# A change to a kernel

A Trainium2 kernel in raw Bass. Each change is traced through the code before it is run; then its result is given, and at the end why.

## The inputs

From the reference program:

~~~python
D_MODEL = 1024
BATCH = 1
SEQ = 512
DEPTH = 2
GRID_W = 64
EPS = 1e-6
A_HEADS = 8
A_KV_HEADS = 2
A_HEAD_DIM = 64
A_GROUP = A_HEADS // A_KV_HEADS
A_BLOCK = 128
ROPE_THETA = 10000.0
ROPE_FREQS = A_HEAD_DIM // 4
DN_HEADS = 8
DN_DK = 64
DN_DV = 64
DN_CONV_W = 5
DN_CHUNK = 64
D_FF = 2816
FFN_CONV_W = 3
N_BRANCH = 2
A_Q = A_HEADS * A_HEAD_DIM
A_KV = A_KV_HEADS * A_HEAD_DIM
DN_QK = DN_HEADS * DN_DK
DN_V = DN_HEADS * DN_DV
SPLIT_SIZES = (A_Q, A_KV, A_KV, DN_QK, DN_QK, DN_V, 2 * DN_HEADS, 2 * DN_HEADS, DN_V, N_BRANCH * D_MODEL)
N_IN = A_Q + 2 * A_KV + 2 * DN_QK + 2 * DN_V + 4 * DN_HEADS + N_BRANCH * D_MODEL
N_MEM = 256
HEAD_DIM = 128
RET_HEADS = D_MODEL // (2 * HEAD_DIM)
RET_DK = HEAD_DIM
RET_DV = HEAD_DIM
RET_CHUNK = 128
ROPE_BASE = 10000.0
HG_HEADS = D_MODEL // (2 * HEAD_DIM)
HG_DK = HEAD_DIM
HG_DV = HEAD_DIM
HG_CHUNK = 64
F_FLOOR = 1e-6
DSA_HEADS = D_MODEL // HEAD_DIM
DSA_HD = HEAD_DIM
DSA_BRANCHES = ((128, 1), (512, 4), (2048, 16))
def setup_inputs(seed=0):
    out = dict(first_inputs(seed))
    for name, value in second_inputs(seed + 1).items():
        if name != "x":
            out[name + "_2"] = value
    return out
def setup_inputs(seed=0):
    import zlib
    import numpy as np
    out = dict(_drawn_inputs(seed))
    spreads = {}
    factors = {'q_norm_g': 8.0,
     'k_norm_g': 8.0,
     'ev_ret_norm_g_2': 7.442,
     'ev_hg_norm_g_2': 7.356,
     'od_q_norm_g_2': 8.0,
     'od_k_norm_g_2': 8.0,
     'xa_norm_g_2': 8.0,
     'xa_mem_norm_g_2': 8.0,
     'xa_q_norm_g_2': 8.0,
     'xa_k_norm_g_2': 8.0,
     'ffn_conv_b_2': 8.0}
    for name, (base, spread) in spreads.items():
        noise = np.random.default_rng([zlib.crc32(name.encode()), seed]).standard_normal(out[name].shape)
        drawn = base * np.exp(spread * noise) if base else spread * noise
        out[name] = jnp.asarray(drawn.astype(out[name].dtype))
    for name, factor in factors.items():
        out[name] = (out[name] * factor).astype(out[name].dtype)
    return out
~~~

## The kernel

This version passes the check below. Parts that the changes do not touch are left out, as marked.

~~~python
from contextlib import ExitStack, contextmanager
import numpy as np
import concourse.bass as bass
from concourse import mybir
P = 128
D_MODEL, SEQ, DEPTH = 1024, 512, 2
KB = D_MODEL // P
NCH = SEQ // P
EPS = 1e-6
A_HEADS, A_KV, A_HD = 8, 2, 64
DN_HEADS, DN_D, DN_CONV_W = 8, 64, 5
D_FF = 2816
# ... lines 13 to 43 left out
def build(nc, w_k8, w_k12, w_k10, xT, memT, par, cst, even, odd, outT, scratch, gate_rows, x_rows):
# ... lines 45 to 48 left out
    with ctx:
# ... lines 50 to 62 left out
        ACT_HI, ACT_LO, H_LO2, H_HI = views(("ACT_HI", 12 * SEQ), ("ACT_LO", 12 * SEQ), ("H_LO2", KB * SEQ),
# ... lines 64 to 79 left out
        FACTORS = sb("FACTORS", [P, SEQ])
# ... lines 81 to 87 left out
        PSUM = ctx.enter_context(nc.psum_tensor("PSUM", [P, 8 * SEQ], F))
# ... lines 89 to 110 left out
        h_hi, h_split = sem("h_hi"), sem("h_split")
# ... lines 112 to 119 left out
        normed, rot_done, qk_ready, factors_ready = sem("normed"), sem("rot_done"), sem("qk_ready"), sem("factors_ready")
# ... lines 121 to 136 left out
        class Need:
            def __init__(self):
                self.seen, self.turn, self.per = {}, None, {}
            def __call__(self, s, n=1):
                k = s.name
                self.seen[k] = self.seen.get(k, 0) + n
                if self.turn is None:
                    return self.seen[k]
                if k not in self.per:
                    raise AssertionError(f"{k} is not counted in this loop")
                return self.turn * self.per[k] + self.seen[k]
            skip = __call__
            @contextmanager
            def loop(self, eng, count, per):
                self.per = {s.name: n for s, n in per.items()}
                start = {k: self.seen.get(k, 0) for k in self.per}
# ... lines 153 to 156 left out
                moved = {k: self.seen.get(k, 0) - start[k] for k in self.per}
                assert moved == self.per, (moved, self.per)
                for k, n in self.per.items():
                    self.seen[k] = start[k] + n * count
                self.per = {}
        taken = {}
        def banks_taken(eng, need, stage):
            for b in range(4):
                eng.wait_ge(bank_free[b], taken[stage][b])
                need.seen[bank_free[b].name] = taken[stage][b]
        need_sp, need_pe, need_act, need_dve, need_pool = (Need() for _ in range(5))
        slot_free = [None] * SLOTS
        def gemm_sp(sp, src, first, slabs, width, halves=False, after=None, begin=None, skipped=0):
            turns, rest = slabs // SLOTS, slabs % SLOTS
            bank = [2 * (s % 2) + 1 if halves else s for s in range(SLOTS)]
            per = 2 if halves else 1
            before = [need_sp.seen.get(bank_full[bank[s]].name, 0) + (s // 2 if halves else 0) for s in range(SLOTS)]
# ... lines 174 to 196 left out
        def gates_sp(sp, first, l):
            base = [need_sp.seen[bank_full[b].name] for b in range(2)]
# ... lines 199 to 221 left out
                slot_free[s] = (bank_full[s % 2], base[s % 2] + (GATES - SLOTS + s) // 2 + 1)
            for b in range(2):
                need_sp.skip(bank_full[b], GATES // 2)
        def split_weights(pool, slabs, width=KB, first=None):
            need = need_pool
            def turn(count, first=None):
                for s in range(count):
                    if first is not None:
                        first(s)
                    raw, hi, lo = (t[s][:, 0:width * P] for t in (SLAB, W_HI, W_LO))
                    value = pool.to_reg(need(slab_in[s], 16))
                    apart(pool)
                    pool.wait_ge(slab_in[s], value)
                    nc.gpsimd.tensor_scalar(hi, raw, 1.0, 0.0, MUL, ADD).then_inc(pool_step, 1)
                    pool.wait_ge(pool_step, need(pool_step))
                    nc.gpsimd.tensor_tensor(lo, raw, hi.bitcast(F), SUB).then_inc(slab_split[s], 1)
            if first is not None:
                turn(SLOTS, first)
                slabs -= SLOTS
            with need.loop(pool, slabs // SLOTS, {slab_in[s]: 16 for s in range(SLOTS)} | {pool_step: SLOTS}):
                turn(SLOTS)
            turn(slabs % SLOTS)
# ... lines 244 to 250 stand in the diff
                return [(s, 2 * (s % 2), 0, kb // 2), (s, 2 * (s % 2) + 1, kb // 2, kb)] if halves else [(s, s, 0, kb)]
            def opening():
                hi, lo = rhs
                def high(s, k, w, first=False):
                    mm(BANK[s][:, 0:n], tl(w[s], k), hi(k), start=first, stop=False)
                for s in range(2):
                    pe.wait_ge(bank_free[s], need(bank_free[s]))
                    if s == 0:
                        pe.wait_ge(pool_step, 1)
                    else:
                        pe.wait_ge(slab_split[s], need(slab_split[s]))
                    for k in range(kb):
                        pe.wait_ge(h_hi, k + 1)
                        high(s, k, W_HI, k == 0)
                    if s == 0:
                        pe.wait_ge(slab_split[s], need(slab_split[s]))
                    for k in range(kb):
                        high(s, k, W_LO)
                for s in range(2):
                    for k in range(kb):
                        pe.wait_ge(ready, base + k + 1)
                        last = mm(BANK[s][:, 0:n], tl(W_HI[s], k), lo(k), start=False, stop=k == kb - 1)
# ... lines 273 to 276 left out
                for s in range(2, SLOTS):
                    pe.wait_ge(slab_split[s], need(slab_split[s]))
                    pe.wait_ge(bank_free[s], need(bank_free[s]))
                    for k in range(kb):
                        if s == 2 and k == 2:
                            model_rows_pe(pe)
                        high(s, k, W_HI, k == 0)
                        mm(BANK[s][:, 0:n], tl(W_HI[s], k), lo(k), start=False, stop=False)
                        last = mm(BANK[s][:, 0:n], tl(W_LO[s], k), hi(k), start=False, stop=k == kb - 1)
                    last.then_inc(bank_full[s], 1)
                for s in range(SLOTS):
                    need.skip(slab_in[s], 16)
            def staggered():
                head = [(s, 2 * s, 0, kb // 2) if halves else (s, s, 0, kb - 2) for s in range(2)]
                tail = [(s, 2 * s + 1, kb // 2, kb) if halves else (s, s, kb - 2, kb) for s in range(2)]
                return head + tail
            def turn(count, between=None, norm=False, late=False):
                order = (staggered() if late else []) + [part for s in range(2 if late else 0, count) for part in parts_of(s)]
                for s, b, k0, k1 in order:
                    first = 0 if not halves or b % 2 == 0 else kb // 2
                    if k0 == 0:
                        pe.wait_ge(slab_split[s], need(slab_split[s]))
# ... lines 299 to 304 stand in the diff
                        w_hi, w_lo = (t[s][:, k * P:(k + 1) * P] for t in (W_HI, W_LO))
                        if s == 0 and callable(ready):
                            pe.wait_ge(*ready(k))
                        elif s == 0 and ready is not None:
                            pe.wait_ge(ready, base + k + 1)
                        if s == 0 and norm and k == kb - 1:
                            model_sums_pe(pe)
                        mm(out, w_hi, rhs[0](k), start=k == first, stop=False)
                        mm(out, w_hi, rhs[1](k), start=False, stop=False)
                        last = mm(out, w_lo, rhs[0](k), start=False, stop=k == final - 1)
                    if k1 == final:
                        last.then_inc(bank_full[b], 1)
                    if k1 == kb:
                        if s == 1 and norm:
                            model_rows_pe(pe)
                        if between is not None:
                            between(s)
            per = {bank_free[b]: 2 if halves else 1 for b in range(4)} | {slab_in[s]: 16 for s in range(SLOTS)} | \
                {slab_split[s]: 1 for s in range(SLOTS)}
            whole = slabs // SLOTS
            if between is not None:
                for first in range(0, whole * SLOTS, SLOTS):
                    turn(SLOTS, lambda s: between(first + s), norm and first == 0)
            else:
                if late == "opening":
                    opening()
                    whole -= 1
                elif norm or late or whole == 1:
                    turn(SLOTS, norm=norm, late=late)
# ... lines 334 to 337 left out
                turn(slabs % SLOTS)
            if ready is not None and not callable(ready):
                need.skip(ready, kb)
# ... lines 341 to 346 left out
        def banks_idle(pe, stage):
            taken[stage] = [need_pe.seen[bank_free[b].name] + 1 for b in range(4)]
# ... lines 349 to 352 left out
        def skip_banks(need, turns, banks=(0, 1, 2, 3), n=1):
# ... lines 354 to 373 left out
        def model_act(act, gain, hi, stage=None):
            need = need_act
            added = need.seen.get(squares_added.name, 0)
            if stage is not None:
                nc.scalar.activation(STAT[:, 56:57], eps_col(1.0), ACT.Sqrt)
            for k in range(KB):
                if stage is None and k % 2 == 0:
                    act.wait_ge(gate_in[k // 2], 16)
                if stage is not None:
                    b = k % 4
                    act.wait_ge(bank_free[b], taken[stage][b] - (k < 4))
                    need.seen[bank_free[b].name] = taken[stage][b]
# ... lines 386 to 402 left out
        def model_sums_pe(pe):
# ... lines 404 to 406 left out
            squares_at[len(squares_at)] = need.seen.get(sq_done.name, 0)
# ... lines 408 to 416 left out
        def h_lo_dve(dve, k, lo, hi, x=None):
            dve.wait_ge(h_hi, need_dve(h_hi))
            nc.vector.tensor_tensor(lo(k), x(k) if x else blk(H, k), hi(k).bitcast(F), SUB).then_inc(h_split, 1)
        def model_dve(dve, gain, hi, lo, add=True):
            need = need_dve
            seen = squares_at[norms_seen[0]]
            norms_seen[0] += 1
            def add_square(k):
                dve.wait_ge(sq_done, seen + k)
# ... lines 426 to 428 left out
            for k in range(KB):
# ... lines 430 to 436 left out
                nc.vector.scalar_tensor_tensor(lo(k), xb, G(gain, k), hi(k).bitcast(F), MUL, SUB).then_inc(h_split, 1)
# ... lines 438 to 457 left out
        def tile_of(t):
            return lambda k: blk(t, k)
        SQS = [WORK[:, s * 1024:(s + 1) * 1024] for s in range(2)]
        ROOT = WORK[0:64, 2048:2048 + SEQ]
        def norm_blocks(first, heads, ones, eps, scale=1.0, gain=None, per=1, n=SEQ, src=None, sqs=None, root=None, ready=None,
                        by_head=False, tile=None):
            return dict(first=first, heads=heads, ones=ones, eps=eps, scale=scale, gain=gain, per=per, n=n, src=src,
                        sqs=sqs or SQS, root=ROOT if root is None else root, ready=ready, by_head=by_head, tile=tile)
        def norm_square(c, h, j):
            return c["src"](h) if c["src"] else norm_tile(c, h, j)
        def norm_plan(specs):
            return [(c, i, h) for i, c in enumerate(specs) for h in range(c["heads"])]
        def norm_width(c):
            return 2 if c["ones"] == "half" else 1
        def norm_rows(specs):
            return max(c["heads"] * norm_width(c) for c in specs)
# ... lines 474 to 477 left out
            at = CST["pick2" if w == 2 else "pick1"][0] + (64 - w) - (32 * i + h * w)
            return CONST[:, at:at + 64]
        def rstd_col(specs, i, row, t):
            w = norm_rows(specs)
            return RSTD[:, (t * 2 + i) * w + row:(t * 2 + i) * w + row + 1]
        def norms_act(act, *specs, between=None):
            need = need_act
            between = between or (lambda b: None)
            plan = norm_plan(specs)
            done = need.seen.get(ss_done.name, 0)
            for b, (c, i, h) in enumerate(plan):
                n = c["n"]
                between(b)
                if b >= 2:
                    act.wait_ge(ss_done, done + b - 1)
                for j in range(c["per"]):
                    last = nc.scalar.activation(c["sqs"][b % 2][:, j * n:(j + 1) * n], norm_square(c, h, j), ACT.Square)
                last.then_inc(sq_done, 1)
            between(len(plan))
            act.wait_ge(ss_done, need(ss_done, len(plan)))
            for i, c in enumerate(specs):
                last = nc.scalar.activation(c["root"][32 * i:32 * i + 32, :], BANK[4][32 * i:32 * i + 32, :], ACT.Sqrt, scale=c["scale"],
# ... lines 500 to 506 stand in the diff
            between("first")
            if seed is not None:
                mm(BANK[4][0:64, :], C("ident")[0:64, 0:64], seed, start=True, stop=False, skip_group_check=True)
            for b, (c, i, h) in enumerate(plan):
                n = c["n"]
                between(("square", b))
                pe.wait_ge(sq_done, need(sq_done))
                for j in range(c["per"]):
                    last = mm(BANK[4][0:64, 0:n], norm_pick(c, i, h), c["sqs"][b % 2][:, j * n:(j + 1) * n], start=b == 0 and j == 0 and seed is None,
                              stop=b == len(plan) - 1 and j == c["per"] - 1, skip_group_check=True)
                last.then_inc(ss_done, 1)
            between("sums")
            pe.wait_ge(root_done, need(root_done))
            for t in range(NCH):
                last = mm(BANK[2][:, t * 64:(t + 1) * 64], specs[0]["root"][:, t * P:(t + 1) * P], C("ident")[0:64, 0:64], start=True, stop=True)
            last.then_inc(turned, 1)
            between("turned")
            pe.wait_ge(rstd_ready, need(rstd_ready))
            before = need.seen.get(normed.name, 0)
            for b, (c, i, h) in enumerate(plan):
                if b >= 2:
                    pe.wait_ge(normed, before + b - 1)
                w = norm_width(c)
                rows = P // w
                for t in range(c["n"] // P):
                    for hh in range(w):
# ... lines 533 to 539 stand in the diff
            w = norm_rows(specs)
            dve.wait_ge(turned, need(turned))
            nc.vector.reciprocal(RSTD[:, 0:8 * w].rearrange("p (t i r) -> p t i r", t=NCH, i=2),
                                 BANK[2][:, 0:256].rearrange("p (t i r) -> p t i r", t=NCH, i=2)[:, :, :, 0:w]).then_inc(rstd_ready, 1)
            for b, (c, i, h) in enumerate(plan):
                n = c["n"]
                dve.wait_ge(gain_psum, need(gain_psum))
                if c["ready"]:
                    dve.wait_ge(*c["ready"](h))
                for j in range(c["per"]):
                    x = norm_tile(c, h, j)
                    if c["gain"] is None:
                        last = nc.vector.tensor_tensor(x, x, BANK[gains[b % 2]][:, 0:n], MUL)
                    else:
                        last = nc.vector.scalar_tensor_tensor(x, x, G(c["gain"], h if c["by_head"] else j), BANK[gains[b % 2]][:, 0:n], MUL, MUL)
                last.then_inc(normed, 1)
                if b and between is not None:
                    between(b - 1)
            dve.wait_ge(normed, need(normed, len(plan)))
        def norms_done(act):
            act.wait_ge(normed, need_act.seen[normed.name])
        PROB = [WORK[:, t * SEQ:(t + 1) * SEQ] for t in range(2)]
# ... lines 562 to 688 left out
        def w_in_pe(pe):
            gemm_pe(pe, W_IN_SLABS, h_parts(H_LO2), ready=h_split, norm=True, late="opening" if delta_l[0] == 0 else False)
# ... lines 691 to 736 left out
        def grid_act(act):
# ... lines 738 to 741 left out
            def between(b):
# ... lines 743 to 746 left out
            norms_act(act, *grid_norms(delta_l[0]), between=between)
# ... lines 748 to 774 left out
        def grid_pe(pe):
# ... lines 776 to 818 left out
            def between(place):
# ... lines 820 to 825 left out
            norms_pe(pe, *grid_norms(l), gains=GRID_GAINS, between=between)
# ... lines 827 to 850 left out
            for b in range(2):
                pe.wait_ge(bank_free[b], need.seen[bank_free[b].name] + 1)
        def grid_dve(dve, l):
            need = need_dve
            banks_taken(dve, need, f"grid{l}")
            norms_dve(dve, *grid_norms(l), gains=GRID_GAINS)
# ... lines 857 to 1047 left out
        QUERY_ROWS = FACTORS[0:64, :]
        def y_norm(l):
            return norm_blocks(6, PAIRS, "half", 64 * EPS, 1.0 / DN_D, src=lambda p: BANK[p][:], ready=lambda p: nth("oz", p + 1),
                               sqs=[DX[:, 0:SEQ], DX[:, SEQ:]], root=VTOK[0:64, :])
# ... lines 1052 to 1067 left out
        def delta_act(act):
# ... lines 1069 to 1120 left out
            nc.scalar.activation(QUERY_ROWS, BANK[0][0:64, :], ACT.Copy, scale=DN_D * DN_D * EPS).then_inc(dn["square_roots"], 1)
# ... lines 1122 to 1178 left out
            norms_act(act, y_norm(l))
        def delta_pe(pe):
# ... lines 1181 to 1254 left out
            for p in range(PAIRS):
                last = mm(BANK[0][0:64, :], norm_pick(y_norm(l), 0, p), QUERY_SQ[p], start=p == 0, stop=p == PAIRS - 1)
# ... lines 1257 to 1325 left out
            for g in range(2):
# ... lines 1327 to 1329 left out
                for step in range(NCH):
                    order = [(c, p, d, step if d == 0 else NCH - 1 - step) for c, p, d in chains]
                    if step:
                        for c, p, d, n in order:
                            pe.wait_ge(*nth("s", 12 * g + 4 * (step - 1) + c + 1))
                            mm(BANK[4 + c][:, 0:P], tl(A(10 + p), n), ST_[c], start=True, stop=True).then_inc(dn["ks"], 1)
                        for c, p, d, n in order:
                            mm(tl(BANK[p], n), ST_[c], tl(qdec(p, d), n), start=False, stop=False, skip_group_check=True)
                    for c, p, d, n in order:
                        if step:
                            pe.wait_ge(*nth("r", 12 * g + 4 * (step - 1) + c + 1))
                        elif g:
                            pe.wait_ge(*nth("vz", 16 * (g - 1) + 12 + c + 1))
                        rhs = RR_[c] if step else tl(A(14 + p), n)
                        for hh in range(2):
                            last = mm(BANK[4 + c][:, P + hh * 64:P + hh * 64 + 64], tl(mat(p, d), hh * NCH + n), rhs[:, hh * 64:hh * 64 + 64],
                                      start=True, stop=True)
                        last.then_inc(dn["vn"], 1)
                    for c, p, d, n in order:
                        pe.wait_ge(*nth("vz", 16 * g + 4 * step + c + 1))
                        if step < NCH - 1:
                            mm(BANK[4 + c][:, 2 * P:3 * P], tl(kdec(p, d), n), VN_[c], start=True, stop=True).then_inc(dn["su"], 1)
                    for c, p, d, n in order:
                        for hh in range(2):
# ... lines 1354 to 1360 stand in the diff
                dve.wait_ge(*nth("tok_psum", p + 1))
                by_row = KEY_NORM.rearrange("p (n h) -> p n h", n=NCH)[:, :, 2 * p:2 * p + 2].unsqueeze(3).broadcast_to([P, NCH, 2, 64])
                nc.vector.tensor_tensor(A(14 + p).rearrange("p (n h c) -> p n h c", n=NCH, h=2),
                                        BANK[5 + 2 * (p % 2)].rearrange("p (n h c) -> p n h c", n=NCH, h=2), by_row, MUL
                                        ).then_inc(dn["vtok"], 1)
            def picks(p):
                for hh in range(2):
                    last = nc.vector.tensor_scalar(pick_buffer(p, 1, hh), BASE, half_rows(1, 2 * p + hh), None, MUL)
                last.then_inc(dn["pick_v"], 1)
            values(0)
            dve.wait_ge(*nth("rows", 1))
            picks(0)
            picks(1)
            values(1)
            picks(2)
            picks(3)
            values(2)
            values(3)
            for p in range(PAIRS):
                dve.wait_ge(*nth("kk", p + 1))
                for d in range(2):
                    dve.wait_ge(*nth("scaled", 2 * p + d + 1))
# ... lines 1383 to 1450 left out
            norms_dve(dve, y_norm(l), between=lambda b: h_lo_dve(dve, 4 + b, branch_lo, branch_hi, branch))
# ... lines 1452 to 1484 left out
                pool.wait_ge(gate_out[i], 32 * (delta_l[0] + 1))
            pool.wait_ge(*nth("inv", INVERSE_COLS[0]))
            unit_matrices()
            pool.wait_ge(*nth("gpe", 2 * PAIRS))
            pool.wait_ge(*diag_blocks(1, 0))
            nc.gpsimd.memset(STATES, 0.0).then_inc(dn["zero"], 1)
            for g in range(2):
                for p in (2 * g, 2 * g + 1):
                    key_decays(p)
                for p in (2 * g, 2 * g + 1):
                    query_decays(p)
            pool.wait_ge(attn_gates, delta_l[0] + 1)
            pool.wait_ge(*nth(f"kept{KB - 1}", 1))
            for k in range(0, KB, 2):
                both = slice(k * SEQ, (k + 2) * SEQ)
                last = nc.gpsimd.tensor_tensor(H[:, both], H[:, both], X[:, both], MUL)
            last.then_inc(dn["zero"], 1)
            for p in range(PAIRS):
                pool.wait_ge(*nth("oc", p + 1))
                nc.gpsimd.tensor_tensor(A(6 + p), A(6 + p), A(18 + p), MUL).then_inc(dn["oz"], 1)
        def four(ap):
            return ap.rearrange("p (h n c) -> p h n c", h=2, n=NCH)
# ... lines 1507 to 1513 stand in the diff
            sp.wait_ge(dn["zero"], 2 * (l + 1))
            if l:
                sp.dma_start(X[:], x_rows).then_inc(x_in, 16)
            else:
                sp.dma_start(X[:].rearrange("p (k n) -> p k n", k=KB), xT.rearrange("(k p) n -> p k n", p=P)).then_inc(x_in, 16)
            sp.wait_ge(dn["o"], 2 * (l + 1))
            for i in range(4):
                sp.wait_ge(gate_out[i], 32 * (l + 1))
            for i in range(4):
                sp.dma_start(A(10 + 2 * i, 2 * SEQ).rearrange("p (j c) -> p j c", j=2),
                             gate_rows[2 * i:2 * i + 2].rearrange("j p c -> p j c")).then_inc(gate_in[i], 16)
        def branch(k):
            return A(k) if k < 4 else A(6 + k - 4)
        def branch_hi(k):
            return blk(H_LO2, k)
        def mixed_hi(k):
            return blk(ACT_HI, 10 + k) if k < 2 else blk(ACT_LO, k - 2)
        def branch_lo(k):
            return blk(ACT_HI, k if k < 4 else 2 + k)
        def mixed_split(k):
            return bank_free[k % 4], taken[f"gates{delta_l[0]}"][k % 4] + 1 + k // 4
        def gates_act(act):
            for k in range(4, KB):
                act.wait_ge(normed, need_act.seen[normed.name] - KB + k + 1)
                h_hi_act(k, branch_hi, branch)
# ... lines 1539 to 1546 left out
        def gates_dve(dve, l):
            need = need_dve
            h_lo_dve(dve, KB - 1, branch_lo, branch_hi, branch)
# ... lines 1550 to 1565 left out
            for b in range(4):
                need.seen[bank_free[b].name] = taken[f"gates{l}"][b] + 2
        GT, UP = [QF, KF], [VF, KTOK]
        VALUES = [BANK[6], BANK[7]]
        def ffn_pe(pe, stage):
            taken[f"up{stage}"] = [need_pe.seen[bank_free[b].name] + 1 for b in range(4)]
            for part, blocks in enumerate(FFN_PARTS):
                lo = H_LO2 if stage[0] == "1" else H_LO
                gemm_pe(pe, 2 * blocks, h_parts(lo), ready=None if part else h_split, norm=not part)
                gemm_pe(pe, KB, (rhs_of(ACT_HI), rhs_of(ACT_LO)), kb=blocks, ready=act_ready, late=True)
            taken[f"ffn{stage}"] = [need_pe.seen[bank_free[b].name] + 1 for b in range(4)]
# ... lines 1577 to 1605 left out
        def ffn_dve(dve, stage, conv, bias, after=None):
# ... lines 1607 to 1613 left out
            for blocks in FFN_PARTS:
                with need.loop(dve, blocks // 2, per) as i:
                    for s in range(2):
# ... lines 1617 to 1643 left out
                        hi, lo = blk(ACT_HI, i * 2 + s), blk(ACT_LO, i * 2 + s)
# ... lines 1645 to 1793 left out
        def even_norms():
            own = dict(sqs=[DX[:, 0:SEQ], DX[:, SEQ:]], root=RT[0:64, 0:SEQ])
            return (norm_blocks(20, EV_HEADS, "ones", 1.0, 1.0 / HD, gain="ret_g", src=lambda h: A(h), by_head=True,
                                ready=lambda h: (mx["xg"], 2 * h + 2), **own),
                    norm_blocks(24, EV_HEADS, "ones", 1.0, 1.0 / HD, gain="hg_g", src=lambda h: A(4 + h), by_head=True,
                                ready=lambda h: (mx["xg"], 2 * h + 1), **own))
# ... lines 1800 to 1822 left out
        def even_pe(pe):
# ... lines 1824 to 1919 left out
                        chunk_states(h - 1)
                        rotate(h)
                    if lv == 2 and h:
                        from_states(h - 1)
                    if lv == ret_at(h, 3):
                        ret_tokens(h)
                    if lv == ret_at(h, 4):
                        ret_scores(h)
                    if lv == 5 and h < EV_HEADS - 1:
                        v_turn(h + 1)
                    if lv == ret_at(h, 6):
                        ret_out(h)
                    if lv == ret_at(h, 7):
                        ret_centre(h)
                    if (h, lv) in KV_AT:
                        kv_slab_pe(pe, 0, KV_AT.index((h, lv)), KV_EVEN)
            h = EV_HEADS - 1
            values(h)
            k_turn(h)
            chunk_states(h)
            kv_slab_pe(pe, 0, 14, KV_EVEN)
            from_states(h)
# ... lines 1942 to 1948 stand in the diff
                act.wait_ge(*at("cumx", h - 1))
            nc.scalar.activation(LN_F, F_GATE, ACT.Ln).then_inc(mx["head_exp"], 1)
        def even_act(act):
            need = need_act
            nc.scalar.activation(STAT[:, 56:57], eps_col(1.0), ACT.Exp)
            banks_taken(act, need, "even")
            def v_copy(h):
                act.wait_ge(*at("hv", h))
                act.wait_ge(*at("f", h))
                nc.scalar.activation(v_tok(h), HT[:], ACT.Copy).then_inc(mx["head_copy"], 1)
            def decay(h, lv):
                act.wait_ge(mx["diff"], (NLV + 1) * h + lv)
                used = NLV * h + lv - 2 if lv > 2 else NLV * h if lv == 1 else 0
                if used > 0:
                    act.wait_ge(mx["qk"], used)
                    act.wait_ge(mx["kl"], used)
                if lv == 2 and h:
                    act.wait_ge(*at("kd", h - 1))
                nc.scalar.activation(EDEC[(lv - 1) % 2], DIFF[(lv - 1) % 2], ACT.Exp).then_inc(mx["e"], 1)
            def total_decay(h):
                act.wait_ge(*at("cumx", h))
                if h >= 2:
# ... lines 1971 to 2022 left out
            norms_act(act, *even_norms())
# ... lines 2024 to 2042 left out
        def even_dve(dve):
            need = need_dve
            for b in range(4):
                need.seen[bank_free[b].name] = taken["even"][b]
# ... lines 2047 to 2099 left out
            for h in range(EV_HEADS):
                diff(h, 1)
                if h:
                    masked(h - 1, NLV)
                for lv in range(1, NLV + 1):
                    diff(h, lv + 1)
                    queries(h, lv)
                    masked(h, lv - 1)
                    if lv == 1 and h:
                        state(h - 1)
                    if lv == ret_at(h, 2):
                        ret_rotate(h)
                    if lv == ret_at(h, 4):
                        ret_masked(h)
                    if lv == ret_at(h, 5):
                        ret_state(h)
                    if lv == 5 and h < EV_HEADS - 1:
                        if h:
                            dve.wait_ge(*at("kd", h - 1))
                        even_gate(dve, h + 1)
                    if lv == 7 and h < EV_HEADS - 1:
                        even_sums(dve, h + 1)
# ... lines 2122 to 2128 stand in the diff
                if h:
                    pool.wait_ge(*at("rsc", h - 1))
                    pool.wait_ge(*at("rqx", h - 1))
                nc.gpsimd.tensor_tensor(QF[:], A(h), E_("cosr", 0, SEQ), MUL)
                nc.gpsimd.tensor_tensor(KF[:], A(4 + h), E_("cosr", 0, SEQ), MUL).then_inc(mx["ret_scaled"], 1)
            def ret_query(h):
                pool.wait_ge(*at("rqk", h))
                nc.gpsimd.tensor_tensor(tiles(QX_R, NCH), tiles(QF[:], NCH), each(E_("xi", h), NCH), MUL).then_inc(mx["ret_scaled"], 1)
            def keys(h, lv):
                b = LEVELS[lv - 1]
                pool.wait_ge(mx["e"], (NLV + 1) * h + lv)
                used = (NLV + 1) * h + lv - 1
                if used > 0:
                    pool.wait_ge(mx["sc"], used)
                if lv == 2 and h:
                    pool.wait_ge(*at("hk", h - 1))
                nc.gpsimd.tensor_tensor(lower_upper(KL[lv % 2], b)[0], lower_upper(HK[h % 2], b)[0], packed(EDEC[(lv - 1) % 2][:, 0:HALF], b),
                                        MUL).then_inc(mx["kl"], 1)
            def key_decay(h):
                pool.wait_ge(mx["e"], (NLV + 1) * (h + 1))
                pool.wait_ge(mx["sc"], (NLV + 1) * h + NLV)
                nc.gpsimd.tensor_tensor(KL[0], HK[h % 2], EDEC[NLV % 2], MUL).then_inc(mx["head_decayed"], 1)
# ... lines 2151 to 2232 left out
        def dsa_act(act):
            need = need_act
            rows_act(act)
            outs = need.seen[o_done.name]
# ... lines 2237 to 2258 left out
            def out_hi(h):
                act.wait_ge(o_done, outs + 3 * h + 3)
                nc.scalar.activation(blk(ACT_HI, h), D_OUT[h % 2][:], ACT.Copy).then_inc(h_hi, 1)
            sums_seen = need.seen[ss_done.name]
# ... lines 2263 to 2296 left out
        def dsa_pe(pe):
            need = need_pe
            rows_pe(pe)
            evacuated = [need.seen[bank_free[k % 4].name] + k // 4 + 2 for k in range(OD_SLABS)]
            keys_ready = need.seen[qk_ready.name]
            written = need.seen[h_split.name] + KB
# ... lines 2303 to 2348 left out
            def values(i):
                h, part = OD_STEPS[i]
                pe.wait_ge(ptc_done, need(ptc_done))
                if part == 0:
                    pe.wait_ge(tok_ready, toks + h + 1)
                    if h >= 2:
                        pe.wait_ge(h_split, written + h - 1)
# ... lines 2356 to 2359 left out
            def between(k):
# ... lines 2361 to 2373 left out
            toks = need.seen[tok_ready.name]
            gemm_pe(pe, OD_SLABS, h_parts(H_LO), ready=h_split, between=between, norm=True)
# ... lines 2376 to 2389 left out
        def dsa_dve(dve):
# ... lines 2391 to 2426 left out
            def out_lo(h):
                dve.wait_ge(h_hi, need(h_hi))
                nc.vector.tensor_tensor(mixed_lo(1)(h), D_OUT[h % 2][:], blk(ACT_HI, h).bitcast(F), SUB).then_inc(h_split, 1)
# ... lines 2430 to 2461 left out
        def mixed(k):
            return A(20 + k)
        def mixed_lo(l):
            return lambda k: blk(H_LO2, k) if l else blk(ACT_LO, 8 + k) if k < 4 else blk(H_LO2, k - 4)
        def x_hi(k):
            return blk(ACT_HI, 8 + k) if k < 4 else blk(ACT_LO, k - 4)
        def x_lo(l):
            return lambda k: blk(ACT_LO, 4 + k) if l or k < 4 else blk(H_LO2, k)
        def attended_lo(k):
            return blk(ACT_HI, 8 + k) if k < 4 else blk(ACT_LO, k - 4)
# ... lines 2472 to 2475 left out
        def attended_lo_part(h, tp):
            return of_pair(ACT_HI, 8 + 2 * h, tp) if h < 2 else of_pair(ACT_LO, 2 * h - 4, tp)
# ... lines 2478 to 2487 left out
        def xa_act(act, l):
# ... lines 2489 to 2492 left out
            model_act(act, f"xa_g{l}", x_hi, f"mixed{l}")
# ... lines 2494 to 2522 left out
            query_roots(0)
            evacuate(5)
            exps(0)
            evacuate(6)
            exps(1)
            evacuate(7)
            for i in range(XA_STEPS):
                act.wait_ge(pt_done, need(pt_done))
                nc.scalar.activation(X_PROBT[i % 2], X_TURNED[i % 2][:], ACT.Copy).then_inc(ptc_done, 1)
                if i + 2 < XA_STEPS:
                    exps(i + 2)
                if i == 0:
                    query_roots(1)
                if i:
                    out_hi(i - 1)
            out_hi(XA_STEPS - 1)
            skip_banks(need, 2)
        def out_pe(pe, l):
            gemm_pe(pe, 8, (rhs_of(ACT_HI), mixed_lo(l)), ready=h_split, late=l == 0)
            taken[f"mixed{l}"] = [need_pe.seen[bank_free[b].name] + 1 for b in range(4)]
        def out_act(act, l):
            for k in range(KB if l == 0 else 0):
# ... lines 2545 to 2551 stand in the diff
            evacuated = [need.seen[bank_free[k % 4].name] + k // 4 + 2 for k in range(KB)]
            need.skip(sq_done, XA_HEADS)
            keys_squared = need.seen[sq_done.name]
            def wait_blocks(*ks):
                for k in ks:
                    pe.wait_ge(bank_free[k % 4], evacuated[k])
            def key_sums():
                pe.wait_ge(sq_done, keys_squared)
                for h in range(XA_HEADS):
                    for j in range(2):
                        last = mm(BANK[4][0:64, 0:N_MEM], head_pick(h), key_squares(h)[:, j * N_MEM:(j + 1) * N_MEM], start=h + j == 0,
                                  stop=h == XA_HEADS - 1 and j == 1)
                last.then_inc(ss_done, 1)
            def key_gains():
                pe.wait_ge(mx["kvc"], 16 * l + 16)
                pe.wait_ge(rstd_ready, need(rstd_ready))
                for h in range(XA_HEADS):
                    for t in range(N_MEM // P):
                        last = mm(tl(BANK[6 + h // 2], 2 * (h % 2) + t), KEY_RSTD[:, 2 * h + t:2 * h + t + 1].broadcast_to([P, P]), C("ident"),
                                  start=True, stop=True)
                    if h % 2:
# ... lines 2573 to 2589 left out
            written = need.seen[h_split.name] + KB
            def values(i):
# ... lines 2592 to 2595 left out
                elif i % 2:
                    pe.wait_ge(h_split, written + 2 * h)
# ... lines 2598 to 2604 left out
            def between(k):
# ... lines 2606 to 2618 left out
            gemm_pe(pe, 8, (x_hi, x_lo(l)), ready=h_split, between=between, norm=True)
# ... lines 2620 to 2636 left out
            gemm_pe(pe, 8, (rhs_of(H_LO2), attended_lo), ready=h_split, late=True)
            taken[f"xa_done{l}"] = [need.seen[bank_free[b].name] + 1 for b in range(4)]
        def xa_dve(dve, l):
# ... lines 2640 to 2664 left out
            def out_lo(i):
# ... lines 2666 to 2668 left out
                if tp:
                    last.then_inc(h_split, 2)
# ... lines 2671 to 2704 left out
        def _(pe):
# ... lines 2706 to 2713 left out
            for l in range(DEPTH):
                if l == 0:
                    gemm_pe(pe, 12, h_parts(H_LO), ready=h_split, norm=True)
                    mem_sums_pe(pe)
                    gemm_pe(pe, 4, h_parts(H_LO))
                    mem_rows_pe(pe, 0, KV_EVEN)
                    gemm_pe(pe, 16, h_parts(H_LO))
# ... lines 2721 to 2727 left out
        def _(act):
            act.wait_ge(x_in, 16)
            for l in range(DEPTH):
                model_act(act, f"mix_g{l}", tile_of(H_HI), "ffn10" if l else None)
# ... lines 2732 to 2746 left out
                model_act(act, f"ffn_g{l}", tile_of(H_HI), f"out{l}")
                ffn_act(act, f"1{l}", f"fconv{l}", None)
            for l in range(DEPTH):
                model_act(act, f"mix2_g{l}", tile_of(H_HI), "ffn20" if l else "ffn11")
# ... lines 2751 to 2766 left out
                model_act(act, f"ffn2_g{l}", tile_of(H_HI), f"xa_done{l}")
                ffn_act(act, f"2{l}", f"gconv{l}", f"gbias{l}")
        @block.vector
        def _(dve):
# ... lines 2771 to 2773 left out
            def next_mix(n):
                hi, lo = tile_of(H_HI), tile_of(H_LO2 if n < DEPTH else H_LO)
# ... lines 2776 to 2778 left out
            for l in range(DEPTH):
# ... lines 2780 to 2786 left out
                model_dve(dve, f"ffn_g{l}", tile_of(H_HI), tile_of(H_LO2))
                ffn_dve(dve, f"1{l}", f"fconv{l}", None, lambda: next_mix(l + 1))
            for l in range(DEPTH):
# ... lines 2790 to 2810 left out
                model_dve(dve, f"ffn2_g{l}", tile_of(H_HI), tile_of(H_LO))
                ffn_dve(dve, f"2{l}", f"gconv{l}", f"gbias{l}", None if l else lambda: next_mix(DEPTH + 1))
        @block.gpsimd
        def _(pool):
            need = need_pool
            def hold_opening(s):
                if s == 2:
                    pool.wait_ge(h_split, KB)
# ... lines 2819 to 2840 left out
        def _(sp):
# ... lines 2842 to 2865 left out
            for n, products in enumerate(layers):
                od_first = at
                for slabs, halves in products:
                    if slabs == 0:
                        kv_sp(sp, at, n - 2)
                        at += 2 * KB
                    elif slabs == 16:
# ... lines 2873 to 2876 left out
                    else:
                        gemm_sp(sp, w_k8, at, slabs, 4 if halves else KB, False, (lambda: gates_back_sp(sp, n)) if halves else
                                (lambda: mem_sp(sp, mem_again if n == 3 else mem_in)) if n >= 2 and slabs == (32, OD_SLABS)[n - 2] and at == od_first else None, opening_sp, 4 if halves else 0)
                    at += slabs
# ... lines 2881 to 2968 left out
        both = np.arange(2 * FB).reshape(2, FB).T.reshape(-1)
# ... lines 2970 to 2992 left out
        both = np.arange(2 * FB).reshape(2, FB).T.reshape(-1)
# ... lines 2994 to 3028 left out
~~~

## The check

Each version is built for the chip and then run in the instruction-level simulator with its race detector on. The run must end, and the outputs must be finite and agree with the reference within bounds. A version can fail by a data race, a semaphore race, a deadlock, NaN or inf, wrong values, a read of memory that it has not written, or a refusal by the build. The simulator fills memory that was never written with NaN and refuses most reads of bytes that still belong to an earlier tile.

## Change 1, to the kernel above

~~~diff
--- before.py
+++ after.py
@@ -244,7 +244,7 @@
         def whole_slabs(slabs):
             for s in range(SLOTS):
                 need_pool.skip(slab_in[s], 16 * (slabs // SLOTS))
-        def gemm_pe(pe, slabs, rhs, kb=KB, n=SEQ, halves=False, ready=None, between=None, norm=False, late=False):
+        def gemm_pe(pe, slabs, rhs, kb=KB, n=SEQ, halves=False, ready=None, between=None, norm=False, late=False, second_bank=None):
             need = need_pe
             base = need.seen.get(ready.name, 0) if ready is not None and not callable(ready) else 0
             def parts_of(s):
@@ -299,6 +299,8 @@
                         need.skip(slab_in[s], 16)
                     if k0 == first:
                         pe.wait_ge(bank_free[b], need(bank_free[b]))
+                        if b == 1 and k0 == 0 and late and second_bank:
+                            pe.wait_ge(*second_bank)
                     out = BANK[b][:, 0:n]
                     final = kb // 2 if halves and b % 2 == 0 else kb
                     for k in range(k0, k1):
@@ -500,7 +502,7 @@
                                             bias=eps_col(c["eps"])[32 * i:32 * i + 32, :])
             last.then_inc(root_done, 1)
             need.skip(normed, len(plan))
-        def norms_pe(pe, *specs, gains=(0, 1), between=None, seed=None):
+        def norms_pe(pe, *specs, gains=(0, 1), between=None, seed=None, last_bank_later=False):
             need = need_pe
             plan = norm_plan(specs)
             between = between or (lambda place: None)
@@ -533,7 +535,7 @@
                         last = mm(BANK[gains[b % 2]][hh * rows:(hh + 1) * rows, t * P:(t + 1) * P],
                                   rstd_col(specs, i, h * w + hh, t).broadcast_to([P, rows]), C("ident"), start=True, stop=True)
                 last.then_inc(gain_psum, 1)
-            pe.wait_ge(normed, need(normed, len(plan)))
+            pe.wait_ge(normed, need(normed, len(plan)) - last_bank_later)
         def norms_dve(dve, *specs, gains=(0, 1), between=None):
             need = need_dve
             plan = norm_plan(specs)
@@ -1354,7 +1356,7 @@
                             last = mm(tl(BANK[p], n)[64 * hh:64 * hh + 64, :], VN_[c][:, hh * 64:hh * 64 + 64],
                                       tl(qkd(p, d), hh * NCH + n), start=False, stop=True, skip_group_check=True)
                 last.then_inc(dn["o"], 1)
-            norms_pe(pe, y_norm(l), seed=QUERY_ROWS)
+            norms_pe(pe, y_norm(l), seed=QUERY_ROWS, last_bank_later=True)
         def delta_dve(dve, l):
             need = need_dve
             def values(p):
@@ -1507,7 +1509,8 @@
         def gates_pe(pe):
             need = need_pe
             taken[f"gates{delta_l[0]}"] = [need.seen[bank_free[b].name] + 1 for b in range(4)]
-            gemm_pe(pe, 8, (lambda k: branch_hi(4 + k), lambda k: branch_lo(4 + k)), kb=4, ready=h_split, late=True)
+            gemm_pe(pe, 8, (lambda k: branch_hi(4 + k), lambda k: branch_lo(4 + k)), kb=4, ready=h_split, late=True,
+                    second_bank=(normed, need.seen[normed.name]))
             gemm_pe(pe, 8, (mixed_hi, rhs_of(H_LO)), ready=mixed_split, late=True)
             taken[f"out{delta_l[0]}"] = [need.seen[bank_free[b].name] + 1 for b in range(4)]
         def gates_back_sp(sp, l):
@@ -1942,7 +1945,7 @@
             def between(place):
                 if place == "first":
                     kv_slab_pe(pe, 0, 15, KV_EVEN)
-            norms_pe(pe, *even_norms(), between=between)
+            norms_pe(pe, *even_norms(), between=between, last_bank_later=True)
         def even_log_f(act, h):
             act.wait_ge(*at("f", h))
             if h:
@@ -2122,7 +2125,8 @@
             h = EV_HEADS - 1
             masked(h, NLV)
             state(h)
-            norms_dve(dve, *even_norms())
+            low_behind = {0: 0, 4: 1}
+            norms_dve(dve, *even_norms(), between=lambda b: b in low_behind and h_lo_dve(dve, low_behind[b], mixed_lo(0), tile_of(ACT_HI), mixed))
         def even_pool(pool):
             need = need_pool
             def ret_cos(h):
@@ -2545,7 +2549,7 @@
                 act.wait_ge(normed, need_act.seen[normed.name] - KB + k + 1)
                 h_hi_act(k, tile_of(ACT_HI), mixed)
         def out_dve(dve, l):
-            for k in range(KB if l == 0 else 0):
+            for k in range(2, KB if l == 0 else 0):
                 h_lo_dve(dve, k, mixed_lo(l), tile_of(ACT_HI), mixed)
         def xa_pe(pe, l):
             need = need_pe
~~~

### Trace

1. Hunks, in order.
 - `gemm_pe` gains `second_bank=None`; touches a signature only.
 - In `turn`, bank 1's first staggered part may add a wait on `second_bank`.
 - `norms_pe` gains `last_bank_later=False`.
 - Its closing wait on `normed` drops by one when that flag is set.
 - `delta_pe` passes the flag; gain banks 0 and 1.
 - `gates_pe` passes `second_bank=(normed, need.seen[normed.name])` to its first product.
 - `even_pe` passes the flag.
 - `even_dve` runs low parts 0 and 1 inside `norms_dve`; writes ACT_LO blocks 8 and 9, waits `h_hi`, increments `h_split`.
 - `out_dve` starts at k=2 for l=0.

2. The loosened wait. `need(normed, len(plan)) - last_bank_later` still advances `seen` by the full plan, and True counts as 1. In delta the plan has `PAIRS` = 4 blocks, from `for p in range(PAIRS)` beside banks 0 to 3. With a base of N, block b uses bank `gains[b % 2]`: 0, 1, 0, 1. The loop waits N+1 before b=2 and N+2 before b=3. The closing wait is now N+3, so DVE has finished with bank 0 (b=2), while DVE may still read bank 1 for b=3. The question is who writes bank 1 next.

3. Delta's successor is `gates_pe`. Its first gemm has 8 slabs, kb=4, `late=True`, `whole` = 2, so `elif norm or late or whole == 1` runs a first turn with late. `staggered()` gives head (0,0,0,2), (1,1,0,2), then tail (0,0,2,4), (1,1,2,4). Part (0,0,0,2) writes bank 0 after `h_split` base+1 and base+2. Those low parts come from `between=lambda b: h_lo_dve(dve, 4 + b, ...)`, called after blocks b=1 and b=2, so base+2 does not cover b=3's read of bank 1. The new line does: for part (1,1,0,2), `b == 1 and k0 == 0 and late and second_bank` holds, and PE waits `normed` >= N+4 before the first matmul there. `need.seen[normed.name]` is evaluated after `norms_pe` raised it to N+4. The tail part for bank 1 has k0=2 and follows on the same queue. Later turns run with late false, after that wait. Bank 1 closes.

4. Can that wait hang? DVE reaches `normed` N+4 at b=3, which needs `gain_psum` for b=3, issued by PE earlier, and `h_lo_dve(4)` and `h_lo_dve(5)`, which need `h_hi` from `gates_act`. That ACT loop waits `seen - KB + k + 1`: with KB=8 and k=4, N+4-3 = N+1; k=5 gives N+2. Each is met by a block DVE has already issued. No cycle passes through PE's new wait.

5. Bank 2 and bank 4 in delta: bank 2 carried the turned roots, read by DVE's reciprocal, which increments `rstd_ready`; PE waited on that before any gain. Bank 4 was read by ACT's Sqrt, closed by `root_done`. Neither depended on the final `normed` wait.

6. Operands of the gates gemm: `branch_hi` and `branch_lo` are written by ACT and DVE; DVE waits on `h_hi` before each subtraction and then increments `h_split`, and PE waits on it per k. Removing one count from the earlier wait leaves these reads ordered.

7. The even layer. The plan has 4+4 = 8 blocks: b=0..3 are A(20..23), b=4..7 are A(24..27), which are `mixed(0..7)`. The closing wait becomes N+7: bank 0's last use (b=6) is complete, bank 1's (b=7) may be open. `out_pe` passes no `second_bank`. Is that a bank 1 race? `gemm_pe(pe, 8, ..., ready=h_split, late=l == 0)` with kb=8 starts with head (0,0,0,6), waiting `h_split` base+1 to base+6 before part (1,1,0,6). DVE gives base+1 and base+2 from inside `norms_dve`, but base+3 and up only from `out_dve`, after `dve.wait_ge(normed, need(normed, len(plan)))`, that is N+8. So base+6 implies that b=7 has finished reading bank 1, by a chain of semaphores. Bank 1 closes without the extra wait.

8. The count and order of `h_split`: calls 0, 1 (inside), then 2..7: eight increments in k order, matching PE's `base + k + 1`. Each low part also raises `need_dve(h_hi)` by one in the same order as `out_act`'s `h_hi_act(k)`. In `norms_dve`, `between(b - 1)` is called for 0..6; key 0 fires after b=1, key 4 after b=5. Both keys are reached, once.

9. Could the early waits on `h_hi` deadlock? k=0 needs ACT's `h_hi_act(0)`, which waits N+8-8+1 = N+1, b=0's increment. k=1 needs N+2, b=1's. Both precede the calls on DVE. ACT must have left `norms_act`; its last needs are `ss_done` and the square roots, earlier than `turned`, so DVE is already past them. Lines 2024 to 2042 are left out; the per-k wait printed in `out_act` is the only `normed` wait visible on that path. PE for b=2..7 needs only `normed`, which DVE resumes once ACT answers.

10. Data of the early low parts. `x(k)` is A(20) or A(21), finished by DVE's block; `normed` reaches ACT, ACT raises `h_hi`, DVE waits on it, so the same-engine read after write, which the Trainium skill's Vector page says needs a semaphore, has one. Block b=2 and later touch A(22) upward, not these.

11. Write-after-read on ACT_LO 8 and 9. By b=1 the `ready` wait has `xg` >= 2*1+2 = 4, and by b=3 it is 8, so block 9 comes after all of Pool's `xg`; by this wait alone, block 8 may run beside Pool's last four. Roots (RT) and squares (DX) were consumed before `rstd_ready`. Whether Pool still reads an alias of ACT_LO block 8 stands on lines left out (the views and Pool's tail); no printed line shows such a read. The subtraction uses SBUF operands and the same call as before, so its operands are legal.

12. Forecast: no fault follows from the printed lines. The riskiest new access is the gates product's write to bank 1 while DVE may read b=3's gains; `pe.wait_ge(*second_bank)` closes it, and in even the `h_split` base+6 wait does. The remainder of doubt is the unseen alias of ACT_LO block 8. A pass is expected.

Verdict before the run: it passes the check (chance of passing: 84 in 100).

### Result

The version passed the check. It also gave the right result on a Trainium2 chip.

## Why change 1 passed

A near version failed with a data race:

~~~text
PsumBankConflict: PSUM bank conflict (core 0): PE WRITE(PSUM) and the earlier DVE READ(PSUM) both use PSUM bank 1, partitions 0-31, and nothing orders them: the earlier instruction is DVE instruction #515 and engine PE is only synchronized with DVE instructions through #514.
Prior Instruction I-18264 : DVE TensorTensor wait:S[dn_oz]>=4 out=[dt.float32@ARENA_set+4608:[[20480, 128], [1, 512]]] in=[dt.float32@ARENA_set+4608:[[20480, 128], [1, 512]], dt.float32@PSUM_set+512:[[4096, 128], [1, 512]]] op=AluOpType.mult  update:S[normed]++1
[cut]
~~~

From that version to this one:

~~~diff
--- before.py
+++ after.py
@@ -245,5 +245,5 @@
             for s in range(SLOTS):
                 need_pool.skip(slab_in[s], 16 * (slabs // SLOTS))
-        def gemm_pe(pe, slabs, rhs, kb=KB, n=SEQ, halves=False, ready=None, between=None, norm=False, late=False):
+        def gemm_pe(pe, slabs, rhs, kb=KB, n=SEQ, halves=False, ready=None, between=None, norm=False, late=False, second_bank=None):
             need = need_pe
             base = need.seen.get(ready.name, 0) if ready is not None and not callable(ready) else 0
@@ -300,4 +300,6 @@
                     if k0 == first:
                         pe.wait_ge(bank_free[b], need(bank_free[b]))
+                        if b == 1 and k0 == 0 and late and second_bank:
+                            pe.wait_ge(*second_bank)
                     out = BANK[b][:, 0:n]
                     final = kb // 2 if halves and b % 2 == 0 else kb
@@ -1508,5 +1510,6 @@
             need = need_pe
             taken[f"gates{delta_l[0]}"] = [need.seen[bank_free[b].name] + 1 for b in range(4)]
-            gemm_pe(pe, 8, (lambda k: branch_hi(4 + k), lambda k: branch_lo(4 + k)), kb=4, ready=h_split, late=True)
+            gemm_pe(pe, 8, (lambda k: branch_hi(4 + k), lambda k: branch_lo(4 + k)), kb=4, ready=h_split, late=True,
+                    second_bank=(normed, need.seen[normed.name]))
             gemm_pe(pe, 8, (mixed_hi, rhs_of(H_LO)), ready=mixed_split, late=True)
             taken[f"out{delta_l[0]}"] = [need.seen[bank_free[b].name] + 1 for b in range(4)]
~~~

The easiest place to break is bank 1 at the start of the gates product. In `norms_pe`, `need(normed, len(plan)) - last_bank_later` lets PE go on at N+3 of N+4, so DVE may still read bank 1 for block b=3. `staggered()` puts part (1,1,0,2) second, and the low parts it follows, base+1 and base+2, come from `between` after b=1 and b=2 only. The line that keeps it right is `pe.wait_ge(*second_bank)`, with `(normed, need.seen[normed.name])` = N+4, ahead of the first matmul into that bank.

The near version lacks exactly the argument, the wait and the pair in `gates_pe`. Its message names a PE write and a DVE read on PSUM bank 1. The DVE instruction is #515, with `wait:S[dn_oz]>=4` (p+1 = 4, so b=3) and `update:S[normed]++1`. PE was ordered only through #514, likely the low part after b=2. The rule, that two engines on one bank and 32-partition quadrant need an order, comes from the message and the Trainium skill's PSUM page.

The even layer needs no such pair. PE's bank 1 there follows `h_split` base+6, and everything from base+3 on comes after `dve.wait_ge(normed, need(normed, len(plan)))`.

The trace in hindsight. The forecast was right. Step 3 decided it, naming the bank, block b=3 and the closing wait that the near message confirms; step 7 found the different chain that guards the even layer. Recounted: `normed` N+1 and N+2 for k=4 and 5, `h_split` base+6 for the head part, `xg` 4 and 8. Step 11 rested on left-out lines: that Pool raises `xg`, and that Pool no longer reads an alias of ACT_LO block 8. Step 9 also left lines unseen. The pass with the race detector on and the right result on the chip settle both doubts for these runs.

To carry over. When a closing wait on a PSUM reader is loosened by one, find the next writer of the last block's bank at each call site and check that its own waits reach the full count; here one site had that through `h_split`, the other needed a new wait.
